# A change to a kernel

A Trainium2 kernel in raw Bass for eight cores. Each change is traced through the code before it is run; then its result is given, and at the end why.

## The reference

~~~python
import jax, jax.numpy as jnp
from jax import lax
import numpy as np
D_MODEL = 1024
BATCH = 8
SEQ = 2048
DEPTH = 2
CHUNK = 64
PLE_DIM = 256
EPS = 1e-6
HG_HEADS = 4
HG_DK = 128
HG_DV = 128
HG_WIDTH = HG_HEADS * HG_DK
CONV_WIDTH = 512
CONV_K = 31
D_FF = 2816
FFN_CONV_K = 3
COL_Q = HG_WIDTH
COL_F = HG_WIDTH
COL_I = HG_HEADS * HG_DV
COL_OG = HG_HEADS * HG_DV
COL_GLU = 2 * CONV_WIDTH
COL_GATE = 2 * D_MODEL
SPLITS = tuple(int(v) for v in np.cumsum([COL_Q, COL_F, COL_I, COL_OG, COL_GLU, D_MODEL]))
IN_COLS = COL_Q + COL_F + COL_I + COL_OG + COL_GLU + COL_GATE
kernel_name = "hybrid_hgrn2_conformer_convffn_ple"
def rmsnorm(x, g):
    xf = x.astype(jnp.float32)
    y = xf * lax.rsqrt(jnp.mean(xf * xf, axis=-1, keepdims=True) + EPS)
    return (y * g.astype(jnp.float32)).astype(x.dtype)
def layernorm(x, g, b):
    xf = x.astype(jnp.float32)
    mu = jnp.mean(xf, axis=-1, keepdims=True)
    var = jnp.mean(jnp.square(xf - mu), axis=-1, keepdims=True)
    y = (xf - mu) * lax.rsqrt(var + EPS)
    return (y * g.astype(jnp.float32) + b.astype(jnp.float32)).astype(x.dtype)
def causal_dwconv(x, w, b):
    k, c = w.shape
    y = lax.conv_general_dilated(
        x, w[:, None, :].astype(x.dtype), window_strides=(1,), padding=[(k - 1, 0)],
        dimension_numbers=("NWC", "WIO", "NWC"), feature_group_count=c)
    return y + b.astype(x.dtype)
def hgrn2_recurrence(q, k, v, log_f):
    bsz, seq, h, dk = q.shape
    dv = v.shape[-1]
    nc = seq // CHUNK
    def to_chunks(t):
        return t.astype(jnp.float32).reshape(bsz, nc, CHUNK, h, t.shape[-1]).transpose(1, 0, 3, 2, 4)
    qc, kc, vc, gc = to_chunks(q), to_chunks(k), to_chunks(v), to_chunks(log_f)
    mask = jnp.tril(jnp.ones((CHUNK, CHUNK), dtype=bool))[:, :, None]
    def step(state, inp):
        qb, kb, vb, gb = inp
        cum = jnp.cumsum(gb, axis=-2)
        o_inter = jnp.einsum("bhtk,bhkv->bhtv", qb * jnp.exp(cum), state)
        diff = cum[:, :, :, None, :] - cum[:, :, None, :, :]
        decay = jnp.exp(jnp.where(mask, diff, -jnp.inf))
        scores = jnp.einsum("bhtk,bhsk,bhtsk->bhts", qb, kb, decay)
        o_intra = jnp.einsum("bhts,bhsv->bhtv", scores, vb)
        last = cum[:, :, -1:, :]
        new_state = (jnp.exp(last[:, :, 0, :])[..., None] * state
                     + jnp.einsum("bhsk,bhsv->bhkv", kb * jnp.exp(last - cum), vb))
        return new_state, o_inter + o_intra
    s0 = jnp.zeros((bsz, h, dk, dv), jnp.float32)
    _, out = lax.scan(step, s0, (qc, kc, vc, gc))
    return out.transpose(1, 0, 3, 2, 4).reshape(bsz, seq, h, dv)
def setup_inputs(seed: int = 0) -> dict:
    key = jax.random.key(seed)
    ks = iter(jax.random.split(key, 32))
    nrm = lambda shape, scale: jax.random.normal(next(ks), shape, jnp.float32) * scale
    gain = lambda shape: 1.0 + nrm(shape, 0.01)
    return {
        "x": nrm((BATCH, SEQ, D_MODEL), 1.0),
        "p": nrm((DEPTH, BATCH, SEQ, PLE_DIM), 1.0),
        "g_mix": gain((DEPTH, D_MODEL)),
        "w_in": nrm((DEPTH, D_MODEL, IN_COLS), D_MODEL ** -0.5),
        "hg_lb_logits": nrm((DEPTH, HG_WIDTH), 0.5),
        "hg_norm_g": gain((DEPTH, HG_DV)),
        "w_br_a": nrm((DEPTH, HG_HEADS * HG_DV, D_MODEL), (HG_HEADS * HG_DV) ** -0.5),
        "b_glu": nrm((DEPTH, COL_GLU), 0.01),
        "conv_w": nrm((DEPTH, CONV_K, CONV_WIDTH), CONV_K ** -0.5),
        "conv_b": nrm((DEPTH, CONV_WIDTH), 0.01),
        "ln_g": gain((DEPTH, CONV_WIDTH)),
        "ln_b": nrm((DEPTH, CONV_WIDTH), 0.01),
        "w_br_b": nrm((DEPTH, CONV_WIDTH, D_MODEL), CONV_WIDTH ** -0.5),
        "w_out": nrm((DEPTH, D_MODEL, D_MODEL), D_MODEL ** -0.5),
        "g_ffn": gain((DEPTH, D_MODEL)),
        "w_up": nrm((DEPTH, D_MODEL, 2 * D_FF), D_MODEL ** -0.5),
        "ffn_conv_w": nrm((DEPTH, FFN_CONV_K, 2 * D_FF), FFN_CONV_K ** -0.5),
        "ffn_conv_b": nrm((DEPTH, 2 * D_FF), 0.01),
        "w_down": nrm((DEPTH, D_FF, D_MODEL), D_FF ** -0.5),
        "g_ple": gain((DEPTH, D_MODEL)),
        "w_ple_gate": nrm((DEPTH, D_MODEL, D_MODEL), D_MODEL ** -0.5),
        "w_ple_proj": nrm((DEPTH, PLE_DIM, D_MODEL), PLE_DIM ** -0.5),
        "g_final": gain((D_MODEL,)),
    }
def reference(x, p, g_mix, w_in, hg_lb_logits, hg_norm_g, w_br_a, b_glu, conv_w, conv_b,
              ln_g, ln_b, w_br_b, w_out, g_ffn, w_up, ffn_conv_w, ffn_conv_b, w_down,
              g_ple, w_ple_gate, w_ple_proj, g_final):
    bsz, seq, _ = x.shape
    lb_all = jnp.cumsum(jax.nn.softmax(hg_lb_logits.astype(jnp.float32), axis=0), axis=0)
    lb_all = lb_all - lb_all[0:1]
    for i in range(DEPTH):
        h = rmsnorm(x, g_mix[i])
        proj = h @ w_in[i]
        zq, zf, zi, zog, zglu, zga, zgb = jnp.split(proj, SPLITS, axis=-1)
        lb = lb_all[i]
        log_f = jnp.logaddexp(jnp.log(lb), jnp.log1p(-lb) + jax.nn.log_sigmoid(zf.astype(jnp.float32)))
        k_in = -jnp.expm1(log_f)
        q = jax.nn.silu(zq.astype(jnp.float32))
        o = hgrn2_recurrence(q.reshape(bsz, seq, HG_HEADS, HG_DK),
                             k_in.reshape(bsz, seq, HG_HEADS, HG_DK),
                             zi.reshape(bsz, seq, HG_HEADS, HG_DV),
                             log_f.reshape(bsz, seq, HG_HEADS, HG_DK))
        o = rmsnorm(o, hg_norm_g[i]).reshape(bsz, seq, HG_HEADS * HG_DV)
        o = (o * jax.nn.silu(zog.astype(jnp.float32))).astype(x.dtype)
        y_a = o @ w_br_a[i]
        u = zglu + b_glu[i]
        u = u[..., :CONV_WIDTH] * jax.nn.sigmoid(u[..., CONV_WIDTH:])
        u = causal_dwconv(u, conv_w[i], conv_b[i])
        u = jax.nn.silu(layernorm(u, ln_g[i], ln_b[i]))
        y_b = u @ w_br_b[i]
        y = jax.nn.sigmoid(zga) * y_a + jax.nn.sigmoid(zgb) * y_b
        x = x + y @ w_out[i]
        hf = rmsnorm(x, g_ffn[i])
        up = causal_dwconv(hf @ w_up[i], ffn_conv_w[i], ffn_conv_b[i])
        x = x + (jax.nn.silu(up[..., :D_FF]) * up[..., D_FF:]) @ w_down[i]
        gate = jax.nn.sigmoid(rmsnorm(x, g_ple[i]) @ w_ple_gate[i])
        x = x + gate * (p[i] @ w_ple_proj[i])
    return rmsnorm(x, g_final)
~~~

## The kernel

This version passes the check below. Parts that the changes do not touch are left out, as marked.

~~~python
from contextlib import ExitStack
import numpy as np
import concourse.bass as bass
import concourse.mybir as mybir
from concourse.bass_utils import run_bass_kernel_spmd
F32 = mybir.dt.float32
BF16 = mybir.dt.bfloat16
AF = mybir.ActivationFunctionType
ALU = mybir.AluOpType
D = 1024
SEQ = 2048
T = 1024
NHALF = 2
DEPTH = 2
EPS = 1e-6
DFF = 2816
NCOL = 368
C_GMIX, C_GFFN, C_GPLE, C_GFIN, C_HGN, C_BGLU, C_CW, C_CB, C_LNG, C_LNB, C_FW, C_FB, C_LG0, C_LG1 = (
    0, 8, 16, 24, 32, 33, 41, 165, 169, 173, 177, 309, 353, 357)
NCONST = 128 + 128 + 512
ARENA = 77824
NSLOT = 5
class Tl:
    __slots__ = ("ap", "w", "r", "dsem", "dcnt", "name", "dead")
    def __init__(self, ap, name=""):
        self.ap = ap
        self.w = None
        self.r = {}
        self.dsem = None
        self.dcnt = 0
        self.name = name
        self.dead = False
class Bank:
    __slots__ = ("ap", "parts")
    def __init__(self, ap, parts):
        self.ap = ap
        self.parts = parts
# ... lines 38 to 44 left out
class Prog:
    ENG = ("pe", "act", "dve", "pool", "sp")
    def __init__(self, nc, es):
        self.nc = nc
        self.es = es
        self.q = {e: [] for e in self.ENG}
        self.cnt = {e: 0 for e in self.ENG}
        self.sem = {e: es.enter_context(nc.semaphore("s_" + e)) for e in self.ENG}
        self.seen = {e: {} for e in self.ENG}
        self.nsem = 0
    def new_sem(self):
        self.nsem += 1
        return self.es.enter_context(self.nc.semaphore("d%d" % self.nsem))
# ... lines 58 to 82 left out
    def op(self, eng, fn, reads=(), writes=(), inc=True):
        self._wait(eng, self._deps(eng, reads, writes))
        if inc:
            self.cnt[eng] += 1
            c = self.cnt[eng]
            sem = self.sem[eng]
            self.q[eng].append(lambda e, fn=fn, sem=sem: fn(e).then_inc(sem, 1))
        else:
            c = self.cnt[eng] + 1
            self.q[eng].append(fn)
        for t in _flat(reads):
            if t.r.get(eng, 0) < c:
                t.r[eng] = c
        for t in _flat(writes):
            t.w = (eng, c)
            t.r = {}
    def dma(self, eng, fn, out_t=None, in_t=None, sem_t=None):
        reads = [in_t] if in_t is not None else []
        writes = [out_t] if out_t is not None else []
        self._wait(eng, self._deps(eng, reads, writes))
        st = out_t if out_t is not None else sem_t
        if st.dsem is None:
# ... lines 105 to 113 left out
    def run(self, block):
        q = self.q
        @block.tensor
        def _(e):
# ... lines 118 to 120 left out
        def _(e):
# ... lines 122 to 124 left out
        def _(e):
# ... lines 126 to 128 left out
        def _(e):
# ... lines 130 to 132 left out
        def _(e):
            for f in q["sp"]:
                f(e)
def build_nc(n_layers=DEPTH):
    nc = bass.Bass("TRN2", target_bir_lowering=False)
    dr = {}
    def din(name, shape):
        dr[name] = nc.dram_tensor(name, list(shape), F32, kind="ExternalInput").ap()
        return dr[name]
    xT = din("xT", [D, SEQ])
    pT = din("pT", [DEPTH, 256, SEQ])
    cvec_d = din("cvec", [DEPTH, 128, NCOL])
    const_d = din("consts", [128, NCONST])
    w_in = din("w_in", [DEPTH, D, 5120])
    w_br_a = din("w_br_a", [DEPTH, 512, D])
    w_br_b = din("w_br_b", [DEPTH, 512, D])
    w_out = din("w_out", [DEPTH, D, D])
    w_up = din("w_up", [DEPTH, D, 2 * DFF])
    w_down = din("w_down", [DEPTH, DFF, D])
    w_pg = din("w_ple_gate", [DEPTH, D, D])
    w_pp = din("w_ple_proj", [DEPTH, 256, D])
    outT = nc.dram_tensor("outT", [D, SEQ], F32, kind="ExternalOutput").ap()
    with ExitStack() as es:
        x_sb = es.enter_context(nc.sbuf_tensor("x_sb", [128, 8, SEQ], F32))
        h_sb = es.enter_context(nc.sbuf_tensor("h_sb", [128, 8, T], BF16))
        ws_sb = es.enter_context(nc.sbuf_tensor("ws_sb", [128, NSLOT, 4096], BF16))
        ar = es.enter_context(nc.sbuf_tensor("arena", [128, ARENA // 2], BF16))
        cv_sb = es.enter_context(nc.sbuf_tensor("cv_sb", [128, DEPTH, NCOL], F32))
        ident_sb = es.enter_context(nc.sbuf_tensor("ident", [128, 128], BF16))
        ones_sb = es.enter_context(nc.sbuf_tensor("ones", [128, 128], BF16))
        mask_sb = es.enter_context(nc.sbuf_tensor("mask", [128, 128], F32))
        smask_sb = es.enter_context(nc.sbuf_tensor("smask", [128, 512], F32))
        S32_sb = es.enter_context(nc.sbuf_tensor("S32", [128, 512], F32))
        uhalo_sb = es.enter_context(nc.sbuf_tensor("uhalo", [128, 4, 32], BF16))
# ... lines 167 to 173 stand in the diff
        block = es.enter_context(nc.Block())
        xt = [[[Tl(x_sb[:, kc, hf * T + t_ * 512:hf * T + (t_ + 1) * 512], "x%d_%d_%d" % (kc, hf, t_)) for t_ in range(2)]
               for hf in range(NHALF)] for kc in range(8)]
        xs = [[Bank(x_sb[:, kc, hf * T:(hf + 1) * T], xt[kc][hf]) for hf in range(NHALF)] for kc in range(8)]
        h = [[Tl(h_sb[:, kc, t_ * 512:(t_ + 1) * 512], "h%d_%d" % (kc, t_)) for t_ in range(2)] for kc in range(8)]
        slots = [Tl(ws_sb[:, i, :], "slot%d" % i) for i in range(NSLOT)]
        cv = [Tl(cv_sb[:, l, :], "cv%d" % l) for l in range(DEPTH)]
        ident = Tl(ident_sb[:], "ident")
        ones = Tl(ones_sb[:], "ones")
        mask = Tl(mask_sb[:], "mask")
        smask = Tl(smask_sb[:], "smask")
        S32 = Tl(S32_sb[:], "S32")
        uhalo = Tl(uhalo_sb[:], "uhalo")
        stash = Tl(stash_sb[:], "stash")
        lbt = Tl(lb_sb[:], "lb")
        lbc = Tl(lbc_sb[:], "lbc")
# ... lines 190 to 195 stand in the diff
        bank2 = [Bank(pss[k][:, :], (bank_t[2 * k], bank_t[2 * k + 1])) for k in range(4)]
        ring = {"one": list(range(8)), "two": [0, 1, 2, 3], "i1": 0, "i2": 0}
        def set_banks(one, two):
            ring["one"], ring["two"], ring["i1"], ring["i2"] = list(one), list(two), 0, 0
        def ps():
            t = bank1[ring["one"][ring["i1"] % len(ring["one"])]]
            ring["i1"] += 1
            return t
        def ps2():
            t = bank2[ring["two"][ring["i2"] % len(ring["two"])]]
            ring["i2"] += 1
            return t
        live = []
        def AR(off, nbytes, dtype=BF16, name=""):
            assert off % 4 == 0 and nbytes % 4 == 0 and off + nbytes <= ARENA, (name, off, nbytes)
            v = ar[:, off // 2:(off + nbytes) // 2]
            if dtype == F32:
                v = v.bitcast(F32)
            t = Tl(v, name)
            keep = []
            for (o, e_, old) in live:
                if o < off + nbytes and off < e_:
                    old.dead = True
                    for k, val in old.r.items():
                        if t.r.get(k, 0) < val:
                            t.r[k] = val
                    if old.w:
                        k, val = old.w
                        if t.r.get(k, 0) < val:
                            t.r[k] = val
                else:
                    keep.append((o, e_, old))
            live[:] = keep
            live.append((off, off + nbytes, t))
            return t
        def mm(out_t, out_ap, l_t, l_ap, r_t, r_ap, start, stop, inc):
            P.op("pe", lambda e: e.matmul(out_ap, l_ap, r_ap, start=start, stop=stop),
                 reads=[l_t, r_t], writes=[out_t], inc=inc)
        def act(out_t, out_ap, in_t, in_ap, func, bias=None, scale=None, rd=()):
            kw = {}
            if bias is not None:
                kw["bias"] = bias
            if scale is not None:
                kw["scale"] = scale
            P.op("act", lambda e: e.activation(out=out_ap, in_=in_ap, func=func, **kw),
                 reads=[in_t] + list(rd), writes=[out_t])
        def tt(out_t, out_ap, a_t, a_ap, b_t, b_ap, op, eng="dve"):
            P.op(eng, lambda e: e.tensor_tensor(out=out_ap, in0=a_ap, in1=b_ap, op=op),
                 reads=[a_t, b_t], writes=[out_t])
        def stt(out_t, out_ap, a_t, a_ap, scalar, b_t, b_ap, op0, op1, rd=()):
            P.op("dve", lambda e: e.scalar_tensor_tensor(out=out_ap, in0=a_ap, scalar=scalar, in1=b_ap, op0=op0, op1=op1),
                 reads=[a_t, b_t] + list(rd), writes=[out_t])
        def ts(out_t, out_ap, a_t, a_ap, s1, s2, op0, op1=None, rd=(), eng="dve"):
            if op1 is None:
                P.op(eng, lambda e: e.tensor_scalar(out=out_ap, in0=a_ap, scalar1=s1, scalar2=None, op0=op0),
                     reads=[a_t] + list(rd), writes=[out_t])
            else:
                P.op(eng, lambda e: e.tensor_scalar(out=out_ap, in0=a_ap, scalar1=s1, scalar2=s2, op0=op0, op1=op1),
                     reads=[a_t] + list(rd), writes=[out_t])
        def cp(out_t, out_ap, in_t, in_ap, eng="dve"):
            P.op(eng, lambda e: e.tensor_copy(out=out_ap, in_=in_ap), reads=[in_t], writes=[out_t])
        def mset(t, ap, val, eng="dve"):
            P.op(eng, lambda e: e.memset(ap, val), writes=[t])
# ... lines 259 to 274 left out
        def wrel(i):
            assert i == wstate["released"] + 1, (i, wstate)
            wstate["released"] = i
            w_emit_upto(i + NSLOT)
# ... lines 279 to 330 left out
        def load_x(hf, t_):
            c0 = hf * T + t_ * 512
# ... lines 333 to 354 left out
        def norm_steps(l, hf, gcol, dst, act_only):
# ... lines 356 to 369 left out
            def root(t_):
                act(nrs[t_], nrs[t_].ap, ss[t_], ss[t_].ap, AF.Ln, bias=EPS, scale=1.0 / D)
                act(nrs[t_], nrs[t_].ap, nrs[t_], nrs[t_].ap, AF.Exp, scale=-0.5)
            def scaled(t_, k0):
                for kc in range(k0, k0 + 4):
                    stt(dst[kc][t_], dst[kc][t_].ap, xt[kc][hf][t_], xt[kc][hf][t_].ap, cv[l].ap[:, gcol + kc:gcol + kc + 1],
                        nrs[t_], nrs[t_].ap, ALU.mult, ALU.mult, rd=[cv[l]])
            squares(0)
            yield
            sums(0)
            squares(1)
            yield
            sums(1)
            root(0)
            root(1)
            yield
            scaled(0, 0)
            yield
            scaled(0, 4)
            yield
            scaled(1, 0)
            yield
            scaled(1, 4)
            yield
        def weave(main, side):
            for _ in main:
                if side is not None:
                    next(side, None)
            if side is not None:
                for _ in side:
                    pass
        def kview(st, k, ncol):
# ... lines 402 to 425 stand in the diff
            wfv, wqv = kview(wf, 8, 512), kview(wq, 8, 512)
            wv, wg = wtile(W["v"]), wtile(W["og"])
# ... lines 428 to 600 stand in the diff
                ucb, sqb = ucb2[t_], sqb2[t_]
                for cc in range(4):
                    cp(ucb[cc], ucb[cc].ap, uc32[cc], uc32[cc].ap[:, sl])
                    act(sqb[cc], sqb[cc].ap, uc32[cc], uc32[cc].ap[:, sl], AF.Square)
                p1 = bank1[6 - 2 * t_]
                for cc in range(4):
                    mm(p1, p1.ap, ones, ones.ap, ucb[cc], ucb[cc].ap, cc == 0, cc == 3, cc == 3)
                p2 = bank1[7 - 2 * t_]
                for cc in range(4):
                    mm(p2, p2.ap, ones, ones.ap, sqb[cc], sqb[cc].ap, cc == 0, cc == 3, cc == 3)
                lnp.append((p1, p2))
            for t_ in range(2):
                sl = slice(t_ * 512, (t_ + 1) * 512)
                p1, p2 = lnp[t_]
                mt, vt = mt2[t_], vt2[t_]
                act(mt, mt.ap, p1, p1.ap, AF.Identity, scale=1.0 / 512)
                tt(vt, vt.ap, mt, mt.ap, mt, mt.ap, ALU.mult)
                stt(vt, vt.ap, p2, p2.ap, 1.0 / 512, vt, vt.ap, ALU.mult, ALU.subtract)
                act(vt, vt.ap, vt, vt.ap, AF.Ln, bias=EPS)
                act(vt, vt.ap, vt, vt.ap, AF.Exp, scale=-0.5)
                for cc in range(4):
                    tt(uc32[cc], uc32[cc].ap[:, sl], uc32[cc], uc32[cc].ap[:, sl], mt, mt.ap, ALU.subtract)
# ... lines 623 to 628 stand in the diff
                wga, wgb, wbr = wtile(W["ga%d" % ob]), wtile(W["gb%d" % ob]), wtile(W["br%d" % ob])
                gav, gbv = kview(wga, 8, 512), kview(wgb, 8, 512)
                brav = wbr.ap[:, 0:2048].rearrange("p (k n) -> p k n", k=4)
                brbv = wbr.ap[:, 2048:4096].rearrange("p (k n) -> p k n", k=4)
                for oi in range(4):
                    oc = ob * 4 + oi
                    os_ = slice(oi * 128, (oi + 1) * 128)
                    sa, sb_, t1, t2 = gt[oi % 2]
                    pA, pC = ps2(), ps2()
                    for t_ in range(2):
                        sl = slice(t_ * 512, (t_ + 1) * 512)
                        for kc in range(8):
                            mm(pA, pA.ap[:, sl], wga, gav[:, kc, os_], h[kc][t_], h[kc][t_].ap, kc == 0, kc == 7, kc == 7)
# ... lines 642 to 648 stand in the diff
                    for t_ in range(2):
                        sl = slice(t_ * 512, (t_ + 1) * 512)
                        for kc in range(8):
                            mm(pB, pB.ap[:, sl], wgb, gbv[:, kc, os_], h[kc][t_], h[kc][t_].ap, kc == 0, kc == 7, kc == 7)
                    for t_ in range(2):
                        sl = slice(t_ * 512, (t_ + 1) * 512)
                        for kc in range(4):
                            mm(pD, pD.ap[:, sl], wbr, brbv[:, kc, os_], ucs[kc], ucs[kc].ap[:, sl], kc == 0, kc == 3, kc == 3)
                    act(sb_, sb_.ap, pB, pB.ap, AF.Sigmoid)
                    tt(t2, t2.ap, sb_, sb_.ap, pD, pD.ap, ALU.mult)
                    tt(y[oc], y[oc].ap, t1, t1.ap, t2, t2.ap, ALU.add)
                wrel(W["ga%d" % ob])
                wrel(W["gb%d" % ob])
                wrel(W["br%d" % ob])
            set_banks((6, 7), (0, 1, 2))
            for ob in range(2):
                wo = wtile(W["wo%d" % ob])
                wov = kview(wo, 8, 512)
                for oi in range(4):
                    oc = ob * 4 + oi
                    po = ps2()
                    for t_ in range(2):
                        sl = slice(t_ * 512, (t_ + 1) * 512)
                        for kc in range(8):
                            mm(po, po.ap[:, sl], wo, wov[:, kc, oi * 128:(oi + 1) * 128], y[kc], y[kc].ap[:, sl], kc == 0, kc == 7, kc == 7)
                    tt(xs[oc][hf], xs[oc][hf].ap, po, po.ap, xs[oc][hf], xs[oc][hf].ap, ALU.add)
                    yield
                wrel(W["wo%d" % ob])
        def ple_in(l, hf):
            pbt = AR(45056 + hf * 4096, 4096, BF16, "pb%d" % hf)
            pbv = pbt.ap.rearrange("p (k n) -> p k n", k=2)
            P.dma("pool", lambda e: e.dma_start(out=pbv, in_=pT[l, :, hf * T:(hf + 1) * T].rearrange("(k p) n -> p k n", p=128)), out_t=pbt)
            return pbt, pbv
        def ffn(l, hf, W, pb):
            cvl = cv[l]
# ... lines 684 to 691 left out
            sgt = [AR(69664 + i * 2048, 2048, BF16, "fsg%d" % i) for i in range(2)]
            def ffn_finish(j):
                par = j % 2
                sg = sgt[par]
# ... lines 696 to 699 left out
            for g in range(6):
# ... lines 701 to 703 left out
                wgv, wvv = kview(wg_, 8, nco), kview(wv_, 8, nco)
                for ji in range(nj):
# ... lines 706 to 710 left out
                    for (gv, z, zh, wt_, wvw, jj) in ((0, zg, zgh, wg_, wgv, j), (1, zv, zvh, wv_, wvv, 22 + j)):
# ... lines 712 to 717 left out
                        pz = ps2()
                        for t_ in range(2):
                            sl = slice(t_ * 512, (t_ + 1) * 512)
# ... lines 721 to 723 left out
                        act(ac, ac.ap, pz, pz.ap, AF.Identity, bias=cvl.ap[:, C_FB + jj:C_FB + jj + 1],
                            scale=cvl.ap[:, wc + 2:wc + 3], rd=[cvl])
# ... lines 726 to 796 left out
        def final_steps(hf):
# ... lines 798 to 815 left out
            for t_ in range(2):
                for kc in range(8):
# ... lines 818 to 822 left out
                    P.dma("sp", lambda e, o=o, dst=dst: e.dma_start(out=dst, in_=o.ap), in_t=o, sem_t=o)
# ... lines 824 to 826 left out
        for _ in norm_steps(0, 0, C_GMIX, h, False):
            pass
        P._wait("sp", {"act": P.cnt["act"]})
# ... lines 830 to 846 left out
        for _ in final_steps(1):
            pass
        P._wait("sp", {t.dsem: t.dcnt for t in out_tiles})
# ... lines 850 to 876 left out
    sm = np.ones((128, 512), np.float32)
# ... lines 878 to 904 left out
~~~

## The check

Each version is built for the chip and then run in the instruction-level simulator with its race detector on. The run must end, and the outputs must be finite and agree with the reference within bounds. A version can fail by a data race, a semaphore race, a deadlock, NaN or inf, wrong values, a read of memory that it has not written, or a refusal by the build. The simulator fills memory that was never written with NaN and refuses most reads of bytes that still belong to an earlier tile. The race detector takes semaphore waits and drains, with what follows from them, as order. Queue order serves between TensorE's matmuls and transposes, except in the row-tile case below; on another engine it does not order a compute instruction's write after an earlier compute instruction's read, whatever the distance. It also counts as data races, when nothing orders them, two engines on one PSUM bank and 32-partition quadrant, reads included; two matmuls from different row tiles of one tiling mode into one bank and quadrant; and two Pool instructions in which different Q7 cores both read or both write the same 16 partitions, the cores being counted from each operand's start partition. A wait on an engine's compute instruction covers its earlier compute instructions. Most reads of SBUF or PSUM bytes last written under another tensor's name are refused, padding included.

## Change 1, to the kernel above

~~~diff
--- before.py
+++ after.py
@@ -167,7 +167,7 @@
         stash_sb = es.enter_context(nc.sbuf_tensor("stash", [128, 44, 2], BF16))
         lb_sb = es.enter_context(nc.sbuf_tensor("lb", [128, 4, 4], F32))
         lbc_sb = es.enter_context(nc.sbuf_tensor("lbc", [128, 2, 4], F32))
-        hsm_sb = es.enter_context(nc.sbuf_tensor("hsm", [128, 3, 32], F32))
+        hsm_sb = es.enter_context(nc.sbuf_tensor("hsm", [128, 4, 32], F32))
         lbs_sb = es.enter_context(nc.sbuf_tensor("lbs", [128, 2, 2, 4], F32))
         pss = [es.enter_context(nc.psum_tensor("ps%d" % i, [128, 1024], F32)) for i in range(4)]
         P = Prog(nc, es)
@@ -190,6 +190,7 @@
         elc = Tl(hsm_sb[:, 0, :], "elc")
         emc = Tl(hsm_sb[:, 1, :], "emc")
         mm_ = Tl(hsm_sb[:, 2, :], "m")
+        fac = Tl(hsm_sb[:, 3, :], "fac")
         lbs = Tl(lbs_sb[:], "lbs")
         bank_t = [Tl(pss[i // 2][:, (i % 2) * 512:(i % 2 + 1) * 512], "bank%d" % i) for i in range(8)]
         bank1 = [Bank(t.ap, (t,)) for t in bank_t]
@@ -402,24 +403,26 @@
             return st.ap[:, 0:k * ncol].rearrange("p (k n) -> p k n", k=k)
         def mixer(l, hf, W):
             cvl = cv[l]
-            og_all = AR(0, 8192, BF16, "og")
-            ogv = og_all.ap.rearrange("p (h t) -> p h t", h=4)
             set_banks(range(8), range(4))
-            QT = [AR(16384 + hd * 2048, 2048, BF16, "QT%d" % hd) for hd in range(4)]
-            KT = [AR(24576 + hd * 2048, 2048, BF16, "KT%d" % hd) for hd in range(4)]
-            Vtok = [AR(32768 + j * 1024, 1024, BF16, "V%d" % j) for j in range(8)]
-            sogX = AR(40960, 8192, BF16, "sogX")
-            sogv = sogX.ap.rearrange("p (c h t) -> p c h t", c=8, h=4)
-            Ktok = [AR(49152 + i * 1024, 1024, BF16, "Ktok%d" % i) for i in range(2)]
-            Sb2 = [AR(51200 + i * 1024, 1024, BF16, "Sb%d" % i) for i in range(2)]
-            smT = [AR(53248 + i * 1024, 1024, BF16, "smT%d" % i) for i in range(2)]
-            Sp32 = AR(55296, 2048, F32, "Sp32")
-            for i in range(2):
-                mset(smT[i], smT[i].ap.rearrange("p (h v) -> p h v", h=4)[64:128, :, 0:64], 0.0)
+            sog = [AR(c * 1024, 1024, BF16, "sog%d" % c) for c in range(8)]
+            sogv = ar[:, 0:4096].rearrange("p (c h t) -> p c h t", c=8, h=4)
+            CB = 16384
+            QT = [AR(CB + c * 3072, 1024, BF16, "QT%d" % c) for c in range(8)]
+            KT = [AR(CB + c * 3072 + 1024, 1024, BF16, "KT%d" % c) for c in range(8)]
+            Vtok = [AR(CB + c * 3072 + 2048, 1024, BF16, "V%d" % c) for c in range(8)]
+            qkv = ar[:, CB // 2:CB // 2 + 12288].rearrange("p (c x h t) -> p c x h t", c=8, x=3, h=4)
+            Ktok = [AR(40960 + i * 1024, 1024, BF16, "Ktok%d" % i) for i in range(2)]
+            Sb2 = [AR(43008 + i * 1024, 1024, BF16, "Sb%d" % i) for i in range(2)]
+            smT = [AR(45056 + i * 1024, 1024, BF16, "smT%d" % i) for i in range(2)]
+            Sp = [S32, AR(47104, 2048, F32, "Sp1")]
+            osq_ = [AR(49152 + i * 1024, 1024, BF16, "osq%d" % i) for i in range(2)]
+            osd = AR(51200, 2048, F32, "osd")
+            ot_ = [AR(53248 + i * 2048, 2048, F32, "ot%d" % i) for i in range(2)]
             tmp = [[AR(57344 + (s * 5 + i) * 2048, 2048, F32, "tmp%d_%d" % (s, i)) for i in range(5)] for s in range(2)]
             elc3 = elc.ap.rearrange("p (h c) -> p h c", h=4)
             emc3 = emc.ap.rearrange("p (h c) -> p h c", h=4)
             m3 = mm_.ap.rearrange("p (h c) -> p h c", h=4)
+            fac3 = fac.ap.rearrange("p (h c) -> p h c", h=4)
             if hf == 0:
                 mset(S32, S32.ap, 0.0)
             wf, wq = wtile(W["f"]), wtile(W["q"])
@@ -428,173 +431,189 @@
             wvv, wgv = kview(wv, 8, 512), kview(wg, 8, 512)
             def gate_ph1(hd, t_):
                 lb_a, oml_a, lb_t = lb_ap(l, hd)
-                A, G, B, C, Fq = tmp[(hd * 2 + t_) % 2]
+                A, G, B, C, Fq = tmp[hd % 2]
+                cs = slice(t_ * 4, (t_ + 1) * 4)
                 pf = ps()
                 for kc in range(8):
                     mm(pf, pf.ap, wf, wfv[:, kc, hd * 128:(hd + 1) * 128], h[kc][t_], h[kc][t_].ap, kc == 0, kc == 7, kc == 7)
                 pq = ps()
                 for kc in range(8):
                     mm(pq, pq.ap, wq, wqv[:, kc, hd * 128:(hd + 1) * 128], h[kc][t_], h[kc][t_].ap, kc == 0, kc == 7, kc == 7)
-                j = hd * 2 + t_
+                j = t_ * 4 + hd
+                pv = ps()
+                for kc in range(8):
+                    mm(pv, pv.ap, h[kc][t_], h[kc][t_].ap[:, hd * 128:(hd + 1) * 128], wv, wvv[:, kc, :], kc == 0, kc == 7, kc == 7)
                 pz = ps()
                 for kc in range(8):
                     mm(pz, pz.ap, wg, wgv[:, kc, hd * 128:(hd + 1) * 128], h[kc][t_], h[kc][t_].ap, kc == 0, kc == 7, kc == 7)
-                pv = ps()
-                for kc in range(8):
-                    mm(pv, pv.ap, h[kc][j // 4], h[kc][j // 4].ap[:, (j % 4) * 128:(j % 4 + 1) * 128], wv, wvv[:, kc, :], kc == 0, kc == 7, kc == 7)
                 act(A, A.ap, pf, pf.ap, AF.Tanh, scale=0.5)
                 act(Fq, Fq.ap, pq, pq.ap, AF.Silu)
-                act(sogX, sogv[:, t_ * 4:(t_ + 1) * 4, hd, :], pz, pz.ap.rearrange("p (c t) -> p c t", c=4), AF.Silu)
+                act(Bank(None, sog[cs]), sogv[:, cs, hd, :], pz, pz.ap.rearrange("p (c t) -> p c t", c=4), AF.Silu)
                 ts(A, A.ap, A, A.ap, oml_a, lb_a, ALU.mult, ALU.add, rd=[lb_t])
                 cp(Vtok[j], Vtok[j].ap, pv, pv.ap)
                 ts(G, G.ap, A, A.ap, -1.0, 1.0, ALU.mult, ALU.add)
             def gate_ph2(hd, t_):
-                sl = slice(t_ * 512, (t_ + 1) * 512)
-                A, G, B, C, Fq = tmp[(hd * 2 + t_) % 2]
+                A, G, B, C, Fq = tmp[hd % 2]
+                cs = slice(t_ * 4, (t_ + 1) * 4)
+                four = lambda t: t.ap.rearrange("p (c t) -> p c t", c=4)
                 act(B, B.ap, A, A.ap, AF.Ln)
                 P.op("dve", lambda e, C=C, B=B: e.tensor_tensor_scan(out=C.ap, data0=smask.ap, data1=B.ap, initial=0.0,
                                                                      op0=ALU.mult, op1=ALU.add),
                      reads=[smask, B], writes=[C])
-                c0 = t_ * 4
-                cp(mm_, m3[:, hd, c0:c0 + 4], C, C.ap[:, 63::128])
-                act(emc, emc3[:, hd, c0:c0 + 4], mm_, m3[:, hd, c0:c0 + 4], AF.Exp)
-                C3 = C.ap.rearrange("p (c t) -> p c t", c=4)
-                tt(C, C3, C, C3, mm_, m3[:, hd, c0:c0 + 4].unsqueeze(2).to_broadcast([128, 4, 128]), ALU.subtract)
+                cp(mm_, m3[:, hd, cs], C, C.ap[:, 63::128])
+                act(emc, emc3[:, hd, cs], mm_, m3[:, hd, cs], AF.Exp)
+                tt(C, four(C), C, four(C), mm_, m3[:, hd, cs].unsqueeze(2).to_broadcast([128, 4, 128]), ALU.subtract)
                 act(B, B.ap, C, C.ap, AF.Exp)
                 act(A, A.ap, C, C.ap, AF.Exp, scale=-1.0)
-                cp(elc, elc3[:, hd, c0:c0 + 4], B, B.ap[:, 127::128])
-                tt(QT[hd], QT[hd].ap[:, sl], Fq, Fq.ap, B, B.ap, ALU.mult)
-                tt(KT[hd], KT[hd].ap[:, sl], G, G.ap, A, A.ap, ALU.mult)
-            for hd in range(4):
-                gate_ph1(hd, 0)
-                gate_ph1(hd, 1)
-                gate_ph2(hd, 0)
-                gate_ph2(hd, 1)
+                cp(elc, elc3[:, hd, cs], B, B.ap[:, 127::128])
+                tt(Bank(None, QT[cs]), qkv[:, cs, 0, hd, :], Fq, four(Fq), B, four(B), ALU.mult)
+                tt(Bank(None, KT[cs]), qkv[:, cs, 1, hd, :], G, four(G), A, four(A), ALU.mult)
+            for t_ in range(2):
+                for hp_ in range(2):
+                    gate_ph1(2 * hp_, t_)
+                    gate_ph1(2 * hp_ + 1, t_)
+                    gate_ph2(2 * hp_, t_)
+                    gate_ph2(2 * hp_ + 1, t_)
+            tt(fac, fac3[:, :, 0:7], elc, elc3[:, :, 0:7], emc, emc3[:, :, 1:8], ALU.mult)
             wrel(W["f"])
             wrel(W["q"])
             wrel(W["v"])
             wrel(W["og"])
             UW = 1056
-            u = [AR(67584 + cc * UW * 2, UW * 2, BF16, "u%d" % cc) for cc in range(4)]
+            u = [AR(57344 + cc * UW * 2, UW * 2, BF16, "u%d" % cc) for cc in range(4)]
             sgt = [AR(8192 + i * 2048, 2048, F32, "sgt%d" % i) for i in range(2)]
             wa, wb = wtile(W["glua"]), wtile(W["glub"])
             wav, wbv = kview(wa, 8, 512), kview(wb, 8, 512)
-            for cc in range(4):
-                if hf == 0:
-                    mset(u[cc], u[cc].ap[:, 0:30], 0.0)
-                else:
-                    cp(u[cc], u[cc].ap[:, 0:30], uhalo, uhalo.ap[:, cc, 0:30])
-                for t_ in range(2):
-                    sl = slice(t_ * 512, (t_ + 1) * 512)
-                    pa = ps()
-                    for kc in range(8):
-                        mm(pa, pa.ap, wa, wav[:, kc, cc * 128:(cc + 1) * 128], h[kc][t_], h[kc][t_].ap, kc == 0, kc == 7, kc == 7)
-                    pg = ps()
-                    for kc in range(8):
-                        mm(pg, pg.ap, wb, wbv[:, kc, cc * 128:(cc + 1) * 128], h[kc][t_], h[kc][t_].ap, kc == 0, kc == 7, kc == 7)
-                    sg = sgt[(cc * 2 + t_) % 2]
-                    act(sg, sg.ap, pg, pg.ap, AF.Sigmoid, bias=cvl.ap[:, C_BGLU + 4 + cc:C_BGLU + 5 + cc], rd=[cvl])
-                    stt(u[cc], u[cc].ap[:, 30 + t_ * 512:30 + (t_ + 1) * 512], pa, pa.ap, cvl.ap[:, C_BGLU + cc:C_BGLU + cc + 1],
-                        sg, sg.ap, ALU.add, ALU.mult, rd=[cvl])
-                if hf == 0:
-                    cp(uhalo, uhalo.ap[:, cc, 0:30], u[cc], u[cc].ap[:, T:T + 30])
-            wrel(W["glua"])
-            wrel(W["glub"])
-            osq_ = [AR(57344 + i * 5120, 1024, BF16, "osq%d" % i) for i in range(2)]
-            osd_ = [AR(57344 + i * 5120 + 1024, 2048, F32, "osd%d" % i) for i in range(2)]
-            ot32_ = [AR(57344 + i * 5120 + 3072, 2048, F32, "ot32%d" % i) for i in range(2)]
-            pb = bank1
-            p_o = [pb[0], pb[1]]
-            p_scs = [pb[2], pb[3]]
-            p_kvs = [pb[4], pb[5]]
-            p_ss, p_tr = pb[6], pb[7]
+            uc32 = [None] * 4
+            def dg_tiles(off):
+                whole = AR(off, 7936, BF16, "dg")
+                out = [Tl(whole.ap[:, k * 128:(k + 1) * 128], "dgt%d" % k) for k in range(31)]
+                for t in out:
+                    t.r = dict(whole.r)
+                return whole, out
+            def build_dg(tiles, cc):
+                for k in range(31):
+                    ts(tiles[k], tiles[k].ap, ident, ident.ap, cvl.ap[:, C_CW + cc * 31 + k:C_CW + cc * 31 + k + 1], None, ALU.mult, rd=[cvl])
+            def fill_steps():
+                set_banks((5, 6, 7), ())
+                dg = [dg_tiles(65792), None]
+                build_dg(dg[0][1], 0)
+                for cc in range(4):
+                    if hf == 0:
+                        mset(u[cc], u[cc].ap[:, 0:30], 0.0)
+                    else:
+                        cp(u[cc], u[cc].ap[:, 0:30], uhalo, uhalo.ap[:, cc, 0:30])
+                    for t_ in range(2):
+                        pg = ps()
+                        for kc in range(8):
+                            mm(pg, pg.ap, wb, wbv[:, kc, cc * 128:(cc + 1) * 128], h[kc][t_], h[kc][t_].ap, kc == 0, kc == 7, kc == 7)
+                        sg = sgt[(cc * 2 + t_) % 2]
+                        act(sg, sg.ap, pg, pg.ap, AF.Sigmoid, bias=cvl.ap[:, C_BGLU + 4 + cc:C_BGLU + 5 + cc], rd=[cvl])
+                        yield
+                        pa = ps()
+                        for kc in range(8):
+                            mm(pa, pa.ap, wa, wav[:, kc, cc * 128:(cc + 1) * 128], h[kc][t_], h[kc][t_].ap, kc == 0, kc == 7, kc == 7)
+                        stt(u[cc], u[cc].ap[:, 30 + t_ * 512:30 + (t_ + 1) * 512], pa, pa.ap, cvl.ap[:, C_BGLU + cc:C_BGLU + cc + 1],
+                            sg, sg.ap, ALU.add, ALU.mult, rd=[cvl])
+                        yield
+                    if hf == 0:
+                        cp(uhalo, uhalo.ap[:, cc, 0:30], u[cc], u[cc].ap[:, T:T + 30])
+                wrel(W["glua"])
+                wrel(W["glub"])
+                dg[1] = dg_tiles(8192)
+                build_dg(dg[1][1], 1)
+                for cc in range(4):
+                    for t_ in range(2):
+                        sl = slice(t_ * 512, (t_ + 1) * 512)
+                        pc = ps()
+                        for k in range(31):
+                            tk = dg[cc % 2][1][k]
+                            mm(pc, pc.ap, tk, tk.ap, u[cc], u[cc].ap[:, t_ * 512 + k:t_ * 512 + k + 512], k == 0, k == 30, k == 30)
+                            if k % 8 == 7:
+                                yield
+                        if uc32[cc] is None:
+                            uc32[cc] = AR(CB + cc * 4096, 4096, F32, "uc32_%d" % cc)
+                        act(uc32[cc], uc32[cc].ap[:, sl], pc, pc.ap, AF.Identity, bias=cvl.ap[:, C_CB + cc:C_CB + cc + 1], rd=[cvl])
+                        yield
+                    if cc + 2 < 4:
+                        build_dg(dg[cc % 2][1], cc + 2)
+                for whole, tiles in dg:
+                    for tk in tiles:
+                        for kk, val in list(tk.r.items()) + ([tk.w] if tk.w else []):
+                            if whole.r.get(kk, 0) < val:
+                                whole.r[kk] = val
+            p_tr, p_sc, p_kv, p_o, p_ss = bank1[0:5]
             p_trb = p_tr.ap.bitcast(BF16)
-            S3v = S32.ap.rearrange("p (h v) -> p h v", h=4)
-            Sp3v = Sp32.ap.rearrange("p (h v) -> p h v", h=4)
-            def hg_pre(c):
-                cs = slice(c * 128, (c + 1) * 128)
-                kt, sm, p_sc, p_kv = Ktok[c % 2], smT[c % 2], p_scs[c % 2], p_kvs[c % 2]
-                for hd in range(4):
-                    P.op("pe", lambda e, hd=hd, cs=cs: e.transpose(p_trb[:, hd * 128:(hd + 1) * 128], KT[hd].ap[:, cs], ident.ap),
-                         reads=[KT[hd], ident], writes=[p_tr], inc=(hd == 3))
-                act(kt, kt.ap, p_tr, p_trb[:, 0:512], AF.Copy)
-                for hd in range(4):
-                    b0 = hd * 128
-                    t0_ = c * 128
-                    mm(p_sc, p_sc.ap[:, b0 + 64:b0 + 128], KT[hd], KT[hd].ap[:, cs], QT[hd], QT[hd].ap[:, t0_ + 64:t0_ + 128],
-                       True, True, False)
-                    mm(p_sc, p_sc.ap[0:64, b0:b0 + 64], KT[hd], KT[hd].ap[:, t0_:t0_ + 64], QT[hd], QT[hd].ap[:, t0_:t0_ + 64],
-                       True, True, hd == 3)
-                sm3 = sm.ap.rearrange("p (h v) -> p h v", h=4)
-                sc3 = p_sc.ap.rearrange("p (h v) -> p h v", h=4)
-                tt(sm, sm3[:, :, 64:128], p_sc, sc3[:, :, 64:128],
-                   mask, mask.ap[:, 64:128].unsqueeze(1).to_broadcast([128, 4, 64]), ALU.mult)
-                tt(sm, sm3[0:64, :, 0:64], p_sc, sc3[0:64, :, 0:64],
-                   mask, mask.ap[0:64, 0:64].unsqueeze(1).to_broadcast([64, 4, 64]), ALU.mult)
-                for hd in range(4):
-                    hs = slice(hd * 128, (hd + 1) * 128)
-                    mm(p_kv, p_kv.ap[:, hs], kt, kt.ap[:, hs], Vtok[c], Vtok[c].ap[:, hs], True, True, hd == 3)
-            def hg_rec(c):
-                cs = slice(c * 128, (c + 1) * 128)
-                sm, p_kv, po, Sb = smT[c % 2], p_kvs[c % 2], p_o[c % 2], Sb2[c % 2]
-                tt(Sp32, Sp3v, S32, S3v, emc, emc3[:, :, c:c + 1].to_broadcast([128, 4, 128]), ALU.mult)
-                act(Sb, Sb.ap, Sp32, Sp32.ap, AF.Copy)
-                tt(S32, S32.ap, p_kv, p_kv.ap, Sp32, Sp32.ap, ALU.add)
-                tt(S32, S3v, S32, S3v, elc, elc3[:, :, c:c + 1].to_broadcast([128, 4, 128]), ALU.mult)
-                for hd in range(4):
-                    hs = slice(hd * 128, (hd + 1) * 128)
-                    mm(po, po.ap[:, hs], Vtok[c], Vtok[c].ap[:, hs], sm, sm.ap[:, hs], True, False, False)
-                    mm(po, po.ap[:, hs], Sb, Sb.ap[:, hs], QT[hd], QT[hd].ap[:, cs], False, True, hd == 3)
-                osq, osd, ot32 = osq_[c % 2], osd_[c % 2], ot32_[c % 2]
-                act(osq, osq.ap, po, po.ap, AF.Square)
-                mm(p_ss, p_ss.ap, ones, ones.ap, osq, osq.ap, True, True, True)
-                act(osd, osd.ap, p_ss, p_ss.ap, AF.Ln, bias=EPS, scale=1.0 / 128)
-                act(osd, osd.ap, osd, osd.ap, AF.Exp, scale=-0.5)
-            def hg_post(c):
-                cs = slice(c * 128, (c + 1) * 128)
-                po, osd, ot32 = p_o[c % 2], osd_[c % 2], ot32_[c % 2]
-                stt(ot32, ot32.ap, po, po.ap, cvl.ap[:, C_HGN:C_HGN + 1], osd, osd.ap, ALU.mult, ALU.mult, rd=[cvl])
-                tt(og_all, ogv[:, :, cs], ot32, ot32.ap.rearrange("p (h t) -> p h t", h=4), sogX, sogv[:, c, :, :], ALU.mult)
-            hg_pre(0)
-            for c in range(8):
-                if c + 1 < 8:
-                    hg_pre(c + 1)
-                hg_rec(c)
-                if c >= 1:
-                    hg_post(c - 1)
-            hg_post(7)
-            dg = [AR(24832 + i * 7936, 7936, BF16, "dg%d" % i) for i in range(2)]
-            uc32 = [AR(40704 + cc * 4096, 4096, F32, "uc32_%d" % cc) for cc in range(4)]
-            dgt = [[Tl(dg[i].ap[:, k * 128:(k + 1) * 128], "dgt%d_%d" % (i, k)) for k in range(31)] for i in range(2)]
-            for i in range(2):
-                for k in range(31):
-                    dgt[i][k].r = dict(dg[i].r)
-            def build_dg(cc):
-                for k in range(31):
-                    tk = dgt[cc % 2][k]
-                    ts(tk, tk.ap, ident, ident.ap, cvl.ap[:, C_CW + cc * 31 + k:C_CW + cc * 31 + k + 1], None, ALU.mult, rd=[cvl])
-            build_dg(0)
-            build_dg(1)
-            for cc in range(4):
-                for t_ in range(2):
-                    sl = slice(t_ * 512, (t_ + 1) * 512)
-                    pc = ps()
-                    for k in range(31):
-                        tk = dgt[cc % 2][k]
-                        mm(pc, pc.ap, tk, tk.ap, u[cc], u[cc].ap[:, t_ * 512 + k:t_ * 512 + k + 512], k == 0, k == 30, k == 30)
-                    act(uc32[cc], uc32[cc].ap[:, sl], pc, pc.ap, AF.Identity, bias=cvl.ap[:, C_CB + cc:C_CB + cc + 1], rd=[cvl])
-                if cc + 2 < 4:
-                    build_dg(cc + 2)
-            for i in range(2):
-                for tk in dgt[i]:
-                    for kk, val in list(tk.r.items()) + ([tk.w] if tk.w else []):
-                        if dg[i].r.get(kk, 0) < val:
-                            dg[i].r[kk] = val
+            def rec_steps():
+                h3 = lambda ap: ap.rearrange("p (h v) -> p h v", h=4)
+                def keys(c):
+                    kt = Ktok[c % 2]
+                    for hd in range(4):
+                        hs = slice(hd * 128, (hd + 1) * 128)
+                        P.op("pe", lambda e, hs=hs: e.transpose(p_trb[:, hs], KT[c].ap[:, hs], ident.ap),
+                             reads=[KT[c], ident], writes=[p_tr], inc=(hd == 3))
+                    act(kt, kt.ap, p_tr, p_trb[:, 0:512], AF.Copy)
+                    for hd in range(4):
+                        hs = slice(hd * 128, (hd + 1) * 128)
+                        mm(p_sc, p_sc.ap[:, hs], KT[c], KT[c].ap[:, hs], QT[c], QT[c].ap[:, hs], True, True, hd == 3)
+                    tt(smT[c % 2], h3(smT[c % 2].ap), p_sc, h3(p_sc.ap),
+                       mask, mask.ap.unsqueeze(1).to_broadcast([128, 4, 128]), ALU.mult)
+                def outer(c):
+                    kt = Ktok[c % 2]
+                    for hd in range(4):
+                        hs = slice(hd * 128, (hd + 1) * 128)
+                        mm(p_kv, p_kv.ap[:, hs], kt, kt.ap[:, hs], Vtok[c], Vtok[c].ap[:, hs], True, True, hd == 3)
+                    a_, b_ = Sp[c % 2], Sp[(c + 1) % 2]
+                    tt(b_, b_.ap, p_kv, p_kv.ap, a_, a_.ap, ALU.add)
+                    fc = (fac, fac3[:, :, c:c + 1]) if c < 7 else (elc, elc3[:, :, 7:8])
+                    tt(b_, h3(b_.ap), b_, h3(b_.ap), fc[0], fc[1].to_broadcast([128, 4, 128]), ALU.mult)
+                    if c < 7:
+                        act(Sb2[(c + 1) % 2], Sb2[(c + 1) % 2].ap, b_, b_.ap, AF.Copy)
+                def rows(c):
+                    Sb, sm = Sb2[c % 2], smT[c % 2]
+                    for hd in range(4):
+                        hs = slice(hd * 128, (hd + 1) * 128)
+                        mm(p_o, p_o.ap[:, hs], Vtok[c], Vtok[c].ap[:, hs], sm, sm.ap[:, hs], True, False, False)
+                        mm(p_o, p_o.ap[:, hs], Sb, Sb.ap[:, hs], QT[c], QT[c].ap[:, hs], False, True, hd == 3)
+                    act(osq_[c % 2], osq_[c % 2].ap, p_o, p_o.ap, AF.Square)
+                    stt(ot_[c % 2], ot_[c % 2].ap, p_o, p_o.ap, cvl.ap[:, C_HGN:C_HGN + 1], sog[c], sog[c].ap, ALU.mult, ALU.mult, rd=[cvl])
+                def scale(c):
+                    mm(p_ss, p_ss.ap, ones, ones.ap, osq_[c % 2], osq_[c % 2].ap, True, True, True)
+                    act(osd, osd.ap, p_ss, p_ss.ap, AF.Ln, bias=EPS, scale=1.0 / 128)
+                    act(osd, osd.ap, osd, osd.ap, AF.Exp, scale=-0.5)
+                    tt(sog[c], sog[c].ap, ot_[c % 2], ot_[c % 2].ap, osd, osd.ap, ALU.mult)
+                tt(S32, h3(S32.ap), S32, h3(S32.ap), emc, emc3[:, :, 0:1].to_broadcast([128, 4, 128]), ALU.mult)
+                act(Sb2[0], Sb2[0].ap, S32, S32.ap, AF.Copy)
+                keys(0)
+                yield
+                outer(0)
+                yield
+                for c in range(8):
+                    if c + 1 < 8:
+                        keys(c + 1)
+                    yield
+                    rows(c)
+                    yield
+                    if c + 1 < 8:
+                        outer(c + 1)
+                    yield
+                    scale(c)
+                    yield
+            rec = rec_steps()
+            n_side = 34
+            n_main = 48
+            done = 0
+            for i, _ in enumerate(fill_steps()):
+                while done * n_main < (i + 1) * n_side:
+                    next(rec, None)
+                    done += 1
+            for _ in rec:
+                pass
             ucs = [AR(8192 + cc * 2048, 2048, BF16, "ucs%d" % cc) for cc in range(4)]
-            ucb2 = [[AR(57088 + t_ * 8192 + cc * 1024, 1024, BF16, "ucb%d_%d" % (t_, cc)) for cc in range(4)] for t_ in range(2)]
-            sqb2 = [[AR(61184 + t_ * 8192 + cc * 1024, 1024, BF16, "sqb%d_%d" % (t_, cc)) for cc in range(4)] for t_ in range(2)]
-            mt2 = [AR(16384 + t_ * 4096, 2048, F32, "mt%d" % t_) for t_ in range(2)]
-            vt2 = [AR(18432 + t_ * 4096, 2048, F32, "vt%d" % t_) for t_ in range(2)]
+            ucb2 = [[AR(57344 + t_ * 8192 + cc * 1024, 1024, BF16, "ucb%d_%d" % (t_, cc)) for cc in range(4)] for t_ in range(2)]
+            sqb2 = [[AR(61440 + t_ * 8192 + cc * 1024, 1024, BF16, "sqb%d_%d" % (t_, cc)) for cc in range(4)] for t_ in range(2)]
+            mt2 = [AR(40960 + t_ * 4096, 2048, F32, "mt%d" % t_) for t_ in range(2)]
+            vt2 = [AR(43008 + t_ * 4096, 2048, F32, "vt%d" % t_) for t_ in range(2)]
             lnp = []
             for t_ in range(2):
                 sl = slice(t_ * 512, (t_ + 1) * 512)
@@ -623,6 +642,7 @@
                     tt(uc32[cc], uc32[cc].ap[:, sl], uc32[cc], uc32[cc].ap[:, sl], vt, vt.ap, ALU.mult)
                     act(ucs[cc], ucs[cc].ap[:, sl], uc32[cc], uc32[cc].ap[:, sl], AF.Silu,
                         bias=cvl.ap[:, C_LNB + cc:C_LNB + cc + 1], scale=cvl.ap[:, C_LNG + cc:C_LNG + cc + 1], rd=[cvl])
+            set_banks(range(8), range(4))
             y = [AR(16384 + oc * 2048, 2048, BF16, "y%d" % oc) for oc in range(8)]
             gt = [[AR(32768 + (s * 4 + i) * 4096, 4096, F32, "gt%d_%d" % (s, i)) for i in range(4)] for s in range(2)]
             for ob in range(2):
@@ -642,7 +662,8 @@
                     for t_ in range(2):
                         sl = slice(t_ * 512, (t_ + 1) * 512)
                         for kc in range(4):
-                            mm(pC, pC.ap[:, sl], wbr, brav[:, kc, os_], og_all, ogv[:, kc, sl], kc == 0, kc == 3, kc == 3)
+                            mm(pC, pC.ap[:, sl], wbr, brav[:, kc, os_], Bank(None, sog[t_ * 4:(t_ + 1) * 4]), sogv[:, t_ * 4:(t_ + 1) * 4, kc, :],
+                               kc == 0, kc == 3, kc == 3)
                     act(sa, sa.ap, pA, pA.ap, AF.Sigmoid)
                     tt(t1, t1.ap, sa, sa.ap, pC, pC.ap, ALU.mult)
                     pB, pD = ps2(), ps2()
~~~

### Trace

1. The diff, hunk by hunk.
- `hsm` grows from 3 to 4 rows of 32 fp32, and `fac` is row 3.
- The mixer's arena map changes: `sog[c]` at c*1024, QT/KT/Vtok per chunk at 16384 + 3072c, then Ktok, Sb2, smT, Sp1, osq, osd and ot up to 57344. The memset of `smT[64:128, :, 0:64]` goes.
- Gate phases write through `sogv` and `qkv` with chunk-list dependencies, in half order, and compute `fac`.
- GLU and conv become `fill_steps` on banks 5 to 7. The recurrence becomes `rec_steps` on banks 0 to 4, and the two are interleaved.
- `keys` computes whole 128x128 scores instead of two sub-blocks.
- LayerNorm temporaries move, a `set_banks` is added, and branch A reads `sogv` in place of `ogv`.

2. Arena map. Chunk 7 ends at 16384 + 24576 = 40960, where Ktok starts. Ktok ends at 43008, Sb2 at 45056, smT at 47104, Sp1 at 49152, osq at 51200, osd at 53248, ot at 57344. tmp ends at 77824, which is ARENA. `u` covers 57344 to 65792 and `dg[0]` 65792 to 73728. The second `dg`, 8192 to 16128, overlaps the sgt tiles, and `AR` carries their readers and writers over. No live pair overlaps.

3. Are chunk tiles overwritten by `uc32` while the recurrence still needs them? The fill yields 16 times in GLU and 4 times per conv half, 48 in all; the recurrence yields 2 + 32 = 34. `uc32[0]` (16384 to 20480) is created after 19 fill yields: 19*34/48 = 13.5, so 14 recurrence steps are issued. It covers chunk 0 and QT[1]; `rows(1)` is step 8. `uc32[1]` comes after 27 yields, 20 steps; it reaches chunk 2, whose `rows` is step 12. `uc32[2]` comes after 35, 25 steps; it needs `rows(3)`, step 16. `uc32[3]` comes after 43, 31 steps; it needs `rows(5)`, step 24. All readers are recorded before the `AR` call, so their counts pass to the new tile.

4. PSUM. The recurrence holds `bank1[0:5]`, the fill ring is `(5, 6, 7)`. LayerNorm then takes banks 6, 7, 4, 5 through the same tile objects, so dependencies follow. In `rows`, each head starts with start=True on its own 128 columns and accumulates at once into the same columns. A later head's start clears bits of the bank, as the Trainium skill's page on PSUM says, but the earlier head is finished by then. The sums hold.

5. State chain. The state is first scaled by `emc[0]`. `outer(c)` adds into `Sp[(c+1)%2]` and multiplies by `fac[c]` = elc[c]*emc[c+1], for c = 7 by elc[7], landing in `Sp[0]` = S32. `Sb2[(c+1)%2]` is written in `outer(c+1-1)`, before `rows(c+1)`. For c = 0, `outer(1)` follows `rows(0)`, and its write to Sb2[0] waits on that read. The algebra equals the old form. `fac` columns 0 to 6 are written before any read.

6. Diagonal tiles. `dg_tiles` copies `whole.r` to every sub-tile, and the closing loop folds reads and writes back before `ucs` is placed at 8192. `build_dg(.., cc+2)` tracks per-tile readers. Closed by those loops.

7. Branch A. `sogv[:, t_*4:(t_+1)*4, kc, :]` is 4 x 128 = 512 elements in chunk order, which is token order, against an output `pC.ap[:, sl]` of 512. The output is 2-D and the moving operand 3-D; the builder's shape rule is not printed, so this stays a small open doubt. `scale(c)` writes the gated result in place into `sog[c]`, after `rows(c)` read it. `_flat`'s handling of `Bank` parts given as a list is in left-out lines.

8. Scores. Old code wrote columns t = 64..127 for all s, and for t = 0..63 only `p_sc.ap[0:64, ...]`, with `smT[64:128, :, 0:64]` set to zero. New code: `mm(p_sc, p_sc.ap[:, hs], KT[c], KT[c].ap[:, hs], QT[c], QT[c].ap[:, hs], ...)`, then a multiply by the whole `mask`. The block s in 64..127, t in 0..63 is non-causal, so mask must be 0 there. Is its raw value finite?

9. Magnitudes. `m3` is cum at position 63, C becomes cum - m, QT = q*exp(C), KT = k*exp(-C). For t < 63 and s > 63 both exponents are positive, so a product is k*q*exp(cum_t - cum_s). In layer 0 `lb_all[0]` is 0, so f = sigmoid(zf), with zf near unit normal (normalised x, w_in scaled by D^-0.5). The mean of -log f is about 0.81, its deviation about 0.5. For t = 0, s = 127 the exponent is the sum of 127 steps: mean about 102, deviation about 6, over 128 key channels, 4 heads and 16 chunks.

10. The fp32 maximum is about exp(88.7). k near 0.5 and q near 0.3 remove only about 2 from the exponent. So products of exp(100) and more exceed fp32. Each factor alone, about exp(51) and up to exp(68), fits in bf16, so the overflow comes in the matmul. PSUM receives inf.

11. Does the mask remove it? `tt(smT..., p_sc, ..., mask, ..., ALU.mult)` multiplies; inf times 0 is NaN, and no clamp or select stands between. smT rows s = 64..127 with early t become NaN. `rows` contracts over s, so p_o columns t = 0 and later hold NaN for all value channels, then `osq`, `ot` and `sog[c]`. The old sub-block form skipped exactly this block. Blocks it did compute stay within one 64-step half for s > t, about exp(51), which is finite.

12. Weighing. Interleaving, arena reuse, banks and state algebra close on printed lines. The full-width score product overflows in layer 0, chunk 0, on any schedule with ordinary data, and the multiplicative mask turns it to NaN. The forecast is NaN in the recurrence reaching the output; a build refusal over the 3-D moving operand is a lesser possibility.

Verdict before the run: it produces NaN or inf (chance of passing: 4 in 100).

### Result

The version produced NaN or inf.

~~~text
NonfiniteError: ps0 has 2130 nonfinite elements, 3.2501220703125%
~~~

## Trying a fix

Steps 8 to 11 found it: 2130 is 3.25% of 65536, one 128x512 view, fitting `p_sc` in ps0. The repair leaves the non-causal block uncomputed and zeroed; masking comes too late. `fac` underflows likewise, and step 4 missed two engines reading `p_o`; both are mended.

~~~diff
--- before.py
+++ after.py
@@ -168,5 +168,5 @@
         lb_sb = es.enter_context(nc.sbuf_tensor("lb", [128, 4, 4], F32))
         lbc_sb = es.enter_context(nc.sbuf_tensor("lbc", [128, 2, 4], F32))
-        hsm_sb = es.enter_context(nc.sbuf_tensor("hsm", [128, 4, 32], F32))
+        hsm_sb = es.enter_context(nc.sbuf_tensor("hsm", [128, 3, 32], F32))
         lbs_sb = es.enter_context(nc.sbuf_tensor("lbs", [128, 2, 2, 4], F32))
         pss = [es.enter_context(nc.psum_tensor("ps%d" % i, [128, 1024], F32)) for i in range(4)]
@@ -191,5 +191,4 @@
         emc = Tl(hsm_sb[:, 1, :], "emc")
         mm_ = Tl(hsm_sb[:, 2, :], "m")
-        fac = Tl(hsm_sb[:, 3, :], "fac")
         lbs = Tl(lbs_sb[:], "lbs")
         bank_t = [Tl(pss[i // 2][:, (i % 2) * 512:(i % 2 + 1) * 512], "bank%d" % i) for i in range(8)]
@@ -415,4 +414,6 @@
             Sb2 = [AR(43008 + i * 1024, 1024, BF16, "Sb%d" % i) for i in range(2)]
             smT = [AR(45056 + i * 1024, 1024, BF16, "smT%d" % i) for i in range(2)]
+            for i in range(2):
+                mset(smT[i], smT[i].ap.rearrange("p (h v) -> p h v", h=4)[64:128, :, 0:64], 0.0)
             Sp = [S32, AR(47104, 2048, F32, "Sp1")]
             osq_ = [AR(49152 + i * 1024, 1024, BF16, "osq%d" % i) for i in range(2)]
@@ -423,5 +424,4 @@
             emc3 = emc.ap.rearrange("p (h c) -> p h c", h=4)
             m3 = mm_.ap.rearrange("p (h c) -> p h c", h=4)
-            fac3 = fac.ap.rearrange("p (h c) -> p h c", h=4)
             if hf == 0:
                 mset(S32, S32.ap, 0.0)
@@ -475,5 +475,4 @@
                     gate_ph2(2 * hp_, t_)
                     gate_ph2(2 * hp_ + 1, t_)
-            tt(fac, fac3[:, :, 0:7], elc, elc3[:, :, 0:7], emc, emc3[:, :, 1:8], ALU.mult)
             wrel(W["f"])
             wrel(W["q"])
@@ -556,7 +555,14 @@
                     for hd in range(4):
                         hs = slice(hd * 128, (hd + 1) * 128)
-                        mm(p_sc, p_sc.ap[:, hs], KT[c], KT[c].ap[:, hs], QT[c], QT[c].ap[:, hs], True, True, hd == 3)
-                    tt(smT[c % 2], h3(smT[c % 2].ap), p_sc, h3(p_sc.ap),
-                       mask, mask.ap.unsqueeze(1).to_broadcast([128, 4, 128]), ALU.mult)
+                        b0 = hd * 128
+                        mm(p_sc, p_sc.ap[:, b0 + 64:b0 + 128], KT[c], KT[c].ap[:, hs], QT[c], QT[c].ap[:, b0 + 64:b0 + 128],
+                           True, True, False)
+                        mm(p_sc, p_sc.ap[0:64, b0:b0 + 64], KT[c], KT[c].ap[:, b0:b0 + 64], QT[c], QT[c].ap[:, b0:b0 + 64],
+                           True, True, hd == 3)
+                    sm3, sc3 = h3(smT[c % 2].ap), h3(p_sc.ap)
+                    tt(smT[c % 2], sm3[:, :, 64:128], p_sc, sc3[:, :, 64:128],
+                       mask, mask.ap[:, 64:128].unsqueeze(1).to_broadcast([128, 4, 64]), ALU.mult)
+                    tt(smT[c % 2], sm3[0:64, :, 0:64], p_sc, sc3[0:64, :, 0:64],
+                       mask, mask.ap[0:64, 0:64].unsqueeze(1).to_broadcast([64, 4, 64]), ALU.mult)
                 def outer(c):
                     kt = Ktok[c % 2]
@@ -566,7 +572,7 @@
                     a_, b_ = Sp[c % 2], Sp[(c + 1) % 2]
                     tt(b_, b_.ap, p_kv, p_kv.ap, a_, a_.ap, ALU.add)
-                    fc = (fac, fac3[:, :, c:c + 1]) if c < 7 else (elc, elc3[:, :, 7:8])
-                    tt(b_, h3(b_.ap), b_, h3(b_.ap), fc[0], fc[1].to_broadcast([128, 4, 128]), ALU.mult)
+                    tt(b_, h3(b_.ap), b_, h3(b_.ap), elc, elc3[:, :, c:c + 1].to_broadcast([128, 4, 128]), ALU.mult)
                     if c < 7:
+                        tt(b_, h3(b_.ap), b_, h3(b_.ap), emc, emc3[:, :, c + 1:c + 2].to_broadcast([128, 4, 128]), ALU.mult)
                         act(Sb2[(c + 1) % 2], Sb2[(c + 1) % 2].ap, b_, b_.ap, AF.Copy)
                 def rows(c):
@@ -577,5 +583,6 @@
                         mm(p_o, p_o.ap[:, hs], Sb, Sb.ap[:, hs], QT[c], QT[c].ap[:, hs], False, True, hd == 3)
                     act(osq_[c % 2], osq_[c % 2].ap, p_o, p_o.ap, AF.Square)
-                    stt(ot_[c % 2], ot_[c % 2].ap, p_o, p_o.ap, cvl.ap[:, C_HGN:C_HGN + 1], sog[c], sog[c].ap, ALU.mult, ALU.mult, rd=[cvl])
+                    stt(ot_[c % 2], ot_[c % 2].ap, p_o, p_o.ap, cvl.ap[:, C_HGN:C_HGN + 1], sog[c], sog[c].ap, ALU.mult, ALU.mult,
+                        rd=[cvl, osq_[c % 2]])
                 def scale(c):
                     mm(p_ss, p_ss.ap, ones, ones.ap, osq_[c % 2], osq_[c % 2].ap, True, True, True)
~~~

The overflowing block is never produced and `smT` holds zeros there. `fac` spans 128 decay steps, near exp(-103), below fp32's normal range; scaling by `elc` and then `emc` keeps each stage representable. Naming `osq_` as a read makes VectorE's `p_o` access follow ScalarE's. Branch A's 3-D operand has already built. The remaining risk is a race or a stale arena byte hidden by the first stop, likely in code that rests on left-out dependency lines. Chance of passing: 82 in 100.

The patched version passed the check.

The run confirms that the nonfinite scores are gone, and the patched version was not run on a chip. The patch cures that fault by leaving the overflowing block uncomputed. It gives up the full-width score product and the fused `fac` multiply. Neither the `fac` hunk nor the `osq_` hunk is proven needed. That nothing ordered the two reads of `p_o` is likely but not shown, since `_deps` was left out.

## Why change 1 failed

The rule is fp32 arithmetic applied to the code: a factored exponential is safe only where the product of its factors is in range, and multiplying inf by zero gives NaN. It would harm a chip too. Before the change the two sub-block matmuls skipped the block, and a zero `mset` filled its place in `smT`.

The read of `osq_[c % 2]` likely guards a separate hazard that no message reports: by the Trainium skill's PSUM page, two engines reading one bank and quadrant at once collide.

The trace in hindsight. The trace's forecast was right; steps 9 to 11 decided it.

Step 12 goes too far in "banks and state algebra close on printed lines". In `rows`, the Square on ACT and the `stt` on DVE both read `p_o` after the same matmuls, and no printed wait stands between them. Step 4 looked only at ring sharing, LayerNorm's reuse and start bits. The old kernel's `stt` read `osd`, which depended on the Square. The patched version orders the pair through `osq_`; the race was not run to a report, and `_deps` was left out.

Step 5's algebra holds in exact arithmetic, but the step did not bound `fac` in fp32. In layer 0 the product of `elc[c]` and `emc[c+1]` covers 128 decay steps, near the smallest fp32 values. The patched version applies the two factors in turn.

Step 7's doubt over the 3-D operand is settled by the patched version, which keeps it and passes.

To carry over. When a change computes a formerly skipped non-causal block of factored exponentials, bound the unmasked product against fp32, because a multiplicative mask does not remove inf. Bound fused decay factors against underflow as well. When a consumer of PSUM moves earlier, check that another engine's access to that bank is still ordered with it.
